# A change to a kernel

A Trainium2 kernel in raw Bass. Each change is traced through the code before it is run; then its result is given, and at the end why.

## The inputs

From the reference program:

~~~python
D_MODEL = 1024
BATCH = 1
SEQ = 512
DEPTH = 1
HEAD_DIM = 64
D_ATTN = D_MODEL // 2
D_RWKV = D_MODEL - D_ATTN
D_MIX = D_ATTN + D_RWKV
N_ATTN_HEADS = D_ATTN // HEAD_DIM
N_RWKV_HEADS = D_RWKV // HEAD_DIM
DILATED_BRANCHES = ((128, 1), (512, 4), (2048, 16))
Q_BLOCK = 128
LORA_DECAY = 32
LORA_AAA = 32
LORA_MV = 32
LORA_GATE = 96
D_FF = 4 * D_MODEL
NORM_EPS = 1e-6
GN_EPS = 64e-5
N_SHIFT = 3 * D_RWKV + LORA_DECAY + LORA_AAA + LORA_GATE
N_COLS_FIRST = 3 * D_ATTN + N_SHIFT
N_COLS_REST = N_COLS_FIRST + LORA_MV
N_ATTN_HEADS_2 = 8
ATTN_WIDTH = N_ATTN_HEADS_2 * HEAD_DIM
POOL_WIDTH = D_MODEL - ATTN_WIDTH
POOL_WINDOWS = (2, 4, 8, 16)
N_POOL_GROUPS = len(POOL_WINDOWS)
POOL_GROUP = POOL_WIDTH // N_POOL_GROUPS
IN_WIDTH = 3 * ATTN_WIDTH + POOL_WIDTH
MOBA_BLOCK = 256
MOBA_TOPK = 3
QUERY_CHUNK = 32
D_FF_2 = 4 * D_MODEL
EPS = 1e-6
_drawn_inputs = setup_inputs
def setup_inputs(seed=0):
    out = dict(first_inputs(seed))
    for name, value in second_inputs(seed + 1).items():
        if name != "x":
            out[name + "_2"] = value
    return out
def setup_inputs(seed=0):
    import zlib
    import numpy as np
    out = dict(_drawn_inputs(seed))
    spreads = {}
    factors = {'decay_up': 4.921,
     'aaa_a0': 3.62,
     'gn_w': 3.133,
     'gn_b': 8.0,
     'norm_mix_2': 7.107,
     'pool_scale_2': 21.851,
     'norm_mlp_2': 19.055,
     'norm_final_2': 7.401}
    for name, (base, spread) in spreads.items():
        noise = np.random.default_rng([zlib.crc32(name.encode()), seed]).standard_normal(out[name].shape)
        drawn = base * np.exp(spread * noise) if base else spread * noise
        out[name] = __import__('jax').numpy.asarray(drawn.astype(out[name].dtype))
    for name, factor in factors.items():
        out[name] = (out[name] * factor).astype(out[name].dtype)
    return out
~~~

## The kernel

This version passes the check below. Parts that the changes do not touch are left out, as marked.

~~~python
from contextlib import ExitStack
import numpy as np
import concourse.bass as bass
from concourse import mybir
F32 = mybir.dt.float32
F32R = mybir.dt.float32r
I32 = mybir.dt.int32
ALU = mybir.AluOpType
ACT = mybir.ActivationFunctionType
AX = mybir.AxisListType.X
P = 128
S = 512
TT = S // P
D = 1024
KT = D // P
# ... lines 16 to 24 left out
GW = 256
# ... lines 26 to 44 left out
def program(nc, a, out):
    with ExitStack() as ctx:
# ... lines 47 to 65 left out
        w_raw = sb("w_raw", [P, 2, KT, GW])
# ... lines 67 to 81 left out
        tmp = sb("tmp", [P, 4, S])
# ... lines 83 to 86 left out
        with ExitStack() as s:
            r = held(s)
            h_hi = r("h_hi", [P, KT, S], F32R)
            h_lo = r("h_lo", [P, KT, S], F32R)
# ... lines 91 to 170 left out
        block_hi = w_hi[:, :, :, :].rearrange("q s k n -> q (s k n)")
        block_lo = w_lo[:, :, :, :].rearrange("q s k n -> q (s k n)")
        S1, S2, S4 = by_rows(hn_odd[:, 0:S]), by_rows(hn_odd[:, S:2 * S]), by_rows(rstd[:, :])
# ... lines 174 to 203 left out
        sm = {n: sem(n) for n in names}
        w_in = [sem("w_in_even"), sem("w_in_odd")]
# ... lines 206 to 218 left out
        G_LORA, G_RKV, G_QK1, G_V1, G_OUT1, G_FFN1 = 0, 1, 7, 11, 13, 17
        T_LORA, T_RKV, T_QK1, T_V1, T_OUT1, T_FFN1 = 0, 2, 14, 22, 26, 34
        G_U2, G_IN2, G_OUT2, G_FFN2 = 49, 51, 57, 61
# ... lines 222 to 224 left out
        RKV = (4, 0, 8, 6, 2, 10)
        PREP_IN = (G_RKV + 3, G_RKV + 5, G_QK1 + 1, G_QK1 + 3)
        N_MIX1, N_FFN1, N_MIX2, N_FFN2 = range(4)
        S_MIX1, S_FFN1, S_MIX2, S_FFN2, S_FINAL = 0, 4, 12, 20, 24
        Q_FFN1, Q_MIX2, Q_FFN2, Q_FINAL = 0, 12, 24, 32
# ... lines 230 to 238 stand in the diff
            return (T_FFN1, T_FFN2)[b] + 16 * q + 2 * u
        def square_at(b, q, u):
            return 32 * b + 8 * q + 2 * u
        def done(g):
# ... lines 243 to 254 stand in the diff
        def region(b, q, u, n):
            tile = tile_at(b, q, u)
            return ps[:, 4 + n if u % 2 else (tile + n) % 4, 0:2 * P]
        def half_slot(b, q, u, j, n):
            return tmp[:, 2 * (u % 2) + j, 2 * P * n:2 * P * (n + 1)]
# ... lines 260 to 263 left out
        def landed(g):
            twice = (G_IN2 + n for n, (kind, p) in enumerate(IN2) if kind == "qk")
            return 16 * (g // 2 + 1 + sum(t <= g and t % 2 == g % 2 for t in twice))
# ... lines 267 to 278 left out
        def _(sp):
            def load(g, src, i=None, per=0, n=GW):
                if not (i is None and g < 2):
                    sp.wait_ge(sm["w_lo_ready"], at(g - 1, i, per))
                sp.dma_start(w_raw[:, g % 2, :, 0:n], src.rearrange("(k p) n -> p k n", p=P))\
                    .then_inc(w_in[g % 2], 16)
            def load_x(c):
                sp.dma_start(xn[:, c, :], a["x"][0, rows(c), :]).then_inc(x_in[c], 16)
            def load_gain(dst, src):
                sp.dma_start(dst, src.broadcast_to([P, D])).then_inc(sm["gain_loaded"], 16)
# ... lines 289 to 295 left out
            for name, (row, n) in PAGE.items():
                if name.startswith("mu"):
                    start = {"mu": 0, "mu_wa": 1536, "mu_ag": 1568}[name]
                    src = a["mu_shift"][0, start:start + n * P].rearrange("(k p) -> k p", p=P)
                elif name == "r_k":
                    src = a[name].rearrange("o h n -> (o h n)").rearrange("(k p) -> k p", p=P)
                else:
                    src = a[name][0].rearrange("(k p) -> k p", p=P)
                sp.dma_start(page[row:row + n, :], src).then_inc(sm["page_loaded"], 16)
# ... lines 305 to 307 left out
            for m, src, row in ((0, "decay_up", 0), (1, "aaa_up", 32), (2, "gate_up", 32)):
                lines = a[src].shape[1]
                sp.wait_ge(sm["consts_built"], 2)
                sp.dma_start(lora_up[row:row + lines, m, :], a[src][0]).then_inc(sm["lora_loaded"], 16)
            for n in range(1, 6):
                load_rkv(n)
            with sp.Fori(0, 2) as i:
                load(G_QK1, w1[:, bass.ds(i * 512, GW)], i, 2)
# ... lines 316 to 330 stand in the diff
                load(G_OUT1 + c, a["w_out"][0][:, cols_of(c)])
                if c == 2:
                    sp.wait_ge(sm["y_ready"], NB)
                    load_gain(gpost, a["norm_mix_post"][0:1, :])
                    for t in range(TT):
                        load_x(t)
                    load_gain(gpre, a["norm_ffn_pre"][0:1, :])
            def gains_mix2():
                sp.wait_ge(sm["squared"], 4 + 2 * HT)
                load_gain(gpost, a["norm_ffn_post"][0:1, :])
                load_gain(gpre, a["norm_mix_2"][0:1, :])
# ... lines 342 to 348 stand in the diff
            for n, (kind, p) in enumerate(IN2):
                g = G_IN2 + n
                if kind == "v":
                    load(g, w2[:, 1024 + p * GW:1024 + (p + 1) * GW])
                else:
                    sp.wait_ge(sm["w_lo_ready"], g - 1)
                    for k in range(2):
                        columns = slice(k * 512 + p * P, k * 512 + (p + 1) * P)
                        sp.dma_start(w_raw[:, g % 2, :, k * P:(k + 1) * P], w2[:, columns].rearrange("(k q) n -> q k n", q=P))\
                            .then_inc(w_in[g % 2], 16)
            for n in range(4):
                g, half, columns = G_OUT2 + n, (n + 1) % 2, slice(n // 2 * 512, n // 2 * 512 + 512)
                sp.wait_ge(sm["w_lo_ready"], g - 1)
                sp.dma_start(wide(w_raw, g), a["w_out_2"][0][half * 512:(half + 1) * 512, columns].rearrange("(k q) n -> q k n", q=P))\
# ... lines 363 to 369 stand in the diff
            sp.wait_ge(sm["stored"], 16 * TT)
        @blk.tensor
        def _(pe):
            mm = nc.tensor.matmul
            def product(g, tile, banks, hb, hi, lo, first=True, last=True, i=None, per=0, tper=0, between=None,
                        lower=None):
                pe.wait_ge(sm["w_lo_ready"], at(g + 1, i, per))
                for j in range(2):
                    if first and not (i is None and tile + j < 4):
                        pe.wait_ge(sm["tile_evacuated"], at(tile + j - 3, i, tper))
                    o = ps[:, banks[j], :]
                    for k in range(KT):
                        if lower is not None and j == 0:
                            pe.wait_ge(sm["hlo_ready"], lower + k + 1)
                        whi = w_hi[:, g % 2, k, j * P:(j + 1) * P]
                        wlo = w_lo[:, g % 2, k, j * P:(j + 1) * P]
                        mm(o, whi, hi[:, hb + k, :], start=first and k == 0, stop=False)
                        mm(o, whi, lo[:, hb + k, :], start=False, stop=False)
                        m = mm(o, wlo, hi[:, hb + k, :], start=False, stop=last and k == KT - 1)
                    m.then_inc(sm["mm_done"], 1)
                    if between is not None and j == 0:
                        between()
            def product_loop(g, tile, n, between=None, lower=None):
                with pe.Fori(0, n) as i:
                    for c in range(2):
                        product(g + c, tile + 2 * c, [(tile + 2 * c + j) % 4 for j in range(2)], 0, h_hi, h_lo,
                                i=i, per=2, tper=4, between=between and (lambda: between(i, c)),
                                lower=lower if c == 0 else None)
            def product_natural(g, tile):
                for c in range(2):
                    pe.wait_ge(sm["w_lo_ready"], g + c + 1)
                    for b in range(2):
                        t = tile + 2 * c + b
                        pe.wait_ge(sm["tile_evacuated"], t - 3)
                        for q in range(2):
                            o = ps[:, t % 4, q * GW:(q + 1) * GW]
                            tok = slice((2 * b + q) * P, (2 * b + q + 1) * P)
                            for k in range(KT):
                                whi, wlo = w_hi[:, (g + c) % 2, k, :], w_lo[:, (g + c) % 2, k, :]
# ... lines 409 to 412 left out
            def row_product(o, tok, g, hb, hi, lo, first, last, own=True, ks=range(KT)):
                for k in ks:
                    whi, wlo = w_hi[:, g % 2, k, :], w_lo[:, g % 2, k, :]
# ... lines 416 to 419 left out
            def natural_group(g, tile, hb, hi, lo, first=True, last=True, i=None, per=0, tper=0):
                pe.wait_ge(sm["w_lo_ready"], at(g + 1, i, per))
                for b in range(2):
                    if first:
                        pe.wait_ge(sm["tile_evacuated"], at(tile + b - 3, i, tper))
# ... lines 425 to 428 left out
            def turn_rows(n, c):
# ... lines 430 to 432 left out
                for k in range(KT):
                    m = nc.tensor.transpose(ps[:, 4 + 2 * (c % 2) + k // 4, k % 4 * P:(k % 4 + 1) * P],
                                            hn[c % 2][:, k * P:(k + 1) * P], ident[:, :])
                    if k % 4 == 3:
                        m.then_inc(sm["rows_turned"], 1)
            def last_pair(n, g, tile, part):
                for c, late in ((0, 0), (1, 0), (0, 1), (1, 1), (2, 0), (3, 0), (2, 1), (3, 1)):
                    if c == 0:
                        pe.wait_ge(sm["w_lo_ready"], g + late + 1)
                    if not late:
                        pe.wait_ge(sm["tile_evacuated"], tile + c - 3)
# ... lines 444 to 452 left out
            def half_tokens(n, o, w, half):
                for k in range(KT):
# ... lines 455 to 457 left out
                    whi, wlo = w(w_hi, k), w(w_lo, k)
                    mm(o[:, tok], whi, h_hi[:, k, tok], start=k == 0, stop=False)
                    mm(o[:, tok], whi, h_lo[:, k, tok], start=False, stop=False)
                    m = mm(o[:, tok], wlo, h_hi[:, k, tok], start=False, stop=k == KT - 1)
                return m
            def first_tiles(n, g, tile):
                for half in range(2):
                    for c in range(2):
                        pe.wait_ge(sm["w_lo_ready"], g + c + 1)
# ... lines 467 to 469 left out
                                pe.wait_ge(sm["tile_evacuated"], t - 3)
# ... lines 471 to 476 left out
                                turn_rows(n, 3)
            H_NORM = (H_MIX1, H_FFN1, H_MIX2, H_FFN2)
            def seven_products(b, q, u):
                g, tile, n = group(b, q, u), tile_at(b, q, u), seventh(b, q, u)
                low, high = slice(0, 2 * P), slice(2 * P, 4 * P)
# ... lines 482 to 532 stand in the diff
                    pe.wait_ge(sm["w_lo_ready"], g + 1)
                    for ks in (range(0, 6), range(6, 8)):
                        pe.wait_ge(sm["squared"], squares + ks[-1] + 1)
                        for c in range(TT):
                            if c % 2 == 0 and ks[0] == 0:
                                pe.wait_ge(sm["tile_evacuated"], tile + c // 2 - 3)
# ... lines 539 to 546 left out
            def out_pair(n, g, tile):
                last_pair(n, g, tile, lambda c, late: row_product(
                    ps[:, (tile + c) % 4, late * GW:(late + 1) * GW], rows(c), g + late, 0, h_hi, h_lo, True, True))
# ... lines 550 to 554 left out
            pe.wait_ge(sm["w_lo_ready"], 1)
# ... lines 556 to 581 left out
            def bonus_sum(p):
                pe.wait_ge(sm["bonus_in"], p + 1)
                mm(ps[:, 6, :], ones64[:, :], tmp[:, 1, :], start=True, stop=True).then_inc(sm["bonus_sum"], 1)
# ... lines 585 to 595 left out
            def after(name, count):
                if count > 0:
                    pe.wait_ge(sm[name], count)
# ... lines 599 to 603 left out
            def gram(i, src, done):
                for p in range(HP):
                    for e, c in ((0, 0), (1, 1), (0, 1), (1, 0)):
                        m = mm(ps[half[c], 2 + e, p * P:(p + 1) * P], src[half[e], p, tok(i, c)], kr[half[e], p, :, tok(i, c)],
                               start=True, stop=True)
                        if p == HP - 1 and c != e:
                            m.then_inc(sm[done], 1)
# ... lines 611 to 815 left out
            pe.wait_ge(sm["tile_evacuated"], T_OUT1)
# ... lines 817 to 862 left out
                    pe.wait_ge(sm["tile_evacuated"], T_IN2 + 2 * IN2.index(("qk", p)) + 2)
# ... lines 864 to 876 left out
                    pe.wait_ge(sm["tile_evacuated"], T_IN2 + 2 * IN2.index(("v", p // 2)) + 2)
# ... lines 878 to 902 left out
            def channels(n, base):
                g, tile = G_IN2 + n, T_IN2 + 2 * n
                pe.wait_ge(sm["w_lo_ready"], g + 1)
                for j in range(2):
                    pe.wait_ge(sm["tile_evacuated"], tile + j - 3)
                    o = ps[:, (tile + j) % 4, :]
                    for k in range(KT):
                        whi, wlo = (w[:, g % 2, k, j * P:(j + 1) * P] for w in (w_hi, w_lo))
# ... lines 911 to 922 left out
                        pe.wait_ge(sm["tile_evacuated"], tile + c // 2 - 3)
# ... lines 924 to 930 left out
            def mixed_step(o, c, g, hi, lo, k, first, last):
                whi, wlo = wide(w_hi, g)[:, k, :], wide(w_lo, g)[:, k, :]
# ... lines 933 to 941 left out
            def in_and_attention():
# ... lines 943 to 952 left out
                pe.wait_ge(sm["w_lo_ready"], g + 1)
                pe.wait_ge(sm["hlo_ready"], H_OUT2 + HP)
                for c in range(TT):
                    pe.wait_ge(sm["tile_evacuated"], T_OUT2 + c - 3)
# ... lines 957 to 963 left out
                pe.wait_ge(sm["w_lo_ready"], g + 1)
# ... lines 965 to 981 left out
        def _(act):
            af = nc.scalar.activation
            def split(g, i=None, per=0, n=GW):
                act.wait_ge(w_in[g % 2], at(landed(g), i, 8 * per))
                if not (i is None and g < 2):
                    act.wait_ge(sm["mm_done"], at(done(g - 1), i, 2 * per))
                af(w_hi[:, g % 2, :, 0:n], w_raw[:, g % 2, :, 0:n], ACT.Copy).then_inc(sm["w_hi_ready"], 1)
            def evacuate(g, j, tile, dst, i=None, per=0, func=ACT.Copy, scale=1.0, bank=None):
                act.wait_ge(sm["mm_done"], at(done(g) + j + 1, i, 2 * per))
                af(dst, ps[:, tile % 4 if bank is None else bank, :], func, scale=scale).then_inc(sm["tile_evacuated"], 1)
            def part(src, c, g):
                act.drain()
                af(hn[c % 2][:, 0:src.shape[-1]], src, ACT.Square, accum_out=ssq[:, c, g:g + 1]).then_inc(sm["part_squared"], 1)
# ... lines 995 to 1005 left out
            def upper(n, c):
                for b in range(2):
                    act.wait_ge(sm["rows_turned"], 8 * n + 2 * c + b + 1)
                    af(h_hi[:, 4 * b:4 * b + 4, rows(c)], by_k(ps[:, 4 + 2 * (c % 2) + b, :]), ACT.Copy).then_inc(sm["hhi_ready"], 1)
            roots = [0]
            def split_freed(n, g):
                act.wait_ge(w_in[g % 2], landed(g))
                act.wait_ge(sm["slot_free"], n)
                af(w_hi[:, g % 2, :, :], w_raw[:, g % 2, :, :], ACT.Copy).then_inc(sm["w_hi_ready"], 1)
            def norm_pair(n, g, last, twice):
# ... lines 1016 to 1031 left out
                    second_root(n, 2)
                split(g + 1)
                if twice:
                    second_root(n, 3)
                upper(n, 2)
# ... lines 1037 to 1043 stand in the diff
                block_upper(b, q, u, A11, w_raw[:, g % 2, :, 0:P], 2).then_inc(sm["wb_hi"], 1)
# ... lines 1045 to 1053 stand in the diff
                act.wait_ge(sm["squared"], at_ + j + 1)
                af(half_slot(b, q, u, j, n), region(b, q, u, 0), ACT.Copy).then_inc(sm["u_ready"], 1)
            def rest(b, q, u):
                act.wait_ge(sm["mm_done"], done(group(b, q, u)) + A22 + 1)
                af(half_slot(b, q, u, 1, 0), region(b, q, u, 0), ACT.Relu)
# ... lines 1059 to 1076 stand in the diff
                    act.wait_ge(sm["t_sum"], 3 * b + count)
                else:
                    act.wait_ge(sm["t_pool"], 2 * b + count)
                af(th[:, (1, 0, 2, 3)[n]], src, ACT.Copy).then_inc(sm["t_hi"], 1)
            def down_upper(g, half):
                act.wait_ge(w_in[g % 2], landed(g))
                act.wait_ge(sm["mm_done"], done(g - 1) + 2 * half + 2)
                k = slice(KH * half, KH * (half + 1))
                m = af(w_hi[:, g % 2, k, :], w_raw[:, g % 2, k, :], ACT.Copy)
# ... lines 1086 to 1105 stand in the diff
                    down_upper(group(b, q, 4), 0)
# ... lines 1107 to 1147 stand in the diff
                        if c < 2:
                            split(g + c + 2)
                        if c == 3:
                            upper_a(b, q + 1, 0)
                            upper_sum(b, q + 1, 0, SUM2)
                            upper_sum(b, q + 1, 0, SUM1)
                        for j in range(2):
                            if q == 3:
                                act.wait_ge(sm["tile_evacuated"], tile + 2 * c + j + 1)
                                for t in (2 * j, 2 * j + 1):
                                    part((yw, xn)[b][:, t, cols_of(c)], t, c)
                            elif q == 0 and b == 0:
                                act.wait_ge(sm["mm_done"], done(g + c) + j + 1)
                                af(yw[:, 2 * j:2 * j + 2, cols_of(c)], two(ps[:, (tile + 2 * c + j) % 4, :]), ACT.Copy)\
                                    .then_inc(sm["tile_evacuated"], 1)
# ... lines 1163 to 1171 left out
            split(G_LORA, n=160)
# ... lines 1173 to 1180 left out
            af(par[:, 0:PAGE_ROWS], ps[:, 3, 0:PAGE_ROWS], ACT.Copy).then_inc(sm["par_ready"], 1)
            for j in range(2):
                act.wait_ge(sm["mm_done"], j + 1)
                act.wait_ge(sm["consts_built"], 2)
                af(zraw[:, j, 1:S + 1], ps[:, j, :], ACT.Copy).then_inc(sm["tile_evacuated"], 1)
# ... lines 1186 to 1188 left out
            def lora(p):
# ... lines 1190 to 1192 left out
                af(gT[:, p, :], ps[:, 6, :], ACT.Copy).then_inc(sm["lora_evacuated"], 1)
            def norm_square(p):
# ... lines 1195 to 1199 left out
                af(hsq[:, 0, :], tmp[:, 0, :], ACT.Square).then_inc(sm["kk_sq"], 1)
# ... lines 1201 to 1231 left out
            def natural_v(g, tile):
                for c in range(2):
                    split(g + c + 1)
                    for b in range(2):
                        act.wait_ge(sm["mm_done"], done(g + c) + b + 1)
                        af(Vn[:, 2 * b:2 * b + 2, c * GW:(c + 1) * GW],
                           ps[:, (tile + 2 * c + b) % 4, :].rearrange("p (t n) -> p t n", t=2), ACT.Copy)\
                            .then_inc(sm["tile_evacuated"], 1)
# ... lines 1240 to 1284 left out
            def weights(m):
                n, e = m // 2, m % 2
                w = (n % TT + 1) * P
                at_ = m // 8 * 8 + e * TT + n % TT
# ... lines 1289 to 1394 left out
                        .then_inc(sm["tile_evacuated"], 1)
# ... lines 1396 to 1433 left out
                act.wait_ge(sm["tile_evacuated"], tile + c + 1)
# ... lines 1435 to 1442 left out
            act.wait_ge(sm["tile_evacuated"], T_OUT2 + 4)
# ... lines 1444 to 1447 left out
                act.wait_ge(sm["tile_evacuated"], T_OUT2 + 4 + c + 1)
# ... lines 1449 to 1452 left out
                act.wait_ge(sm["tile_evacuated"], tile + c + 1)
# ... lines 1454 to 1456 left out
        def _(dve):
            v = nc.vector
            def split(g, i=None, per=0, n=GW):
                dve.wait_ge(sm["w_hi_ready"], at(g + 1, i, per))
                v.tensor_tensor(w_lo[:, g % 2, :, 0:n], w_raw[:, g % 2, :, 0:n], w_hi[:, g % 2, :, 0:n].bitcast(F32),
                                ALU.subtract).then_inc(sm["w_lo_ready"], 1)
            def lower(h, k, src):
                dve.wait_ge(sm["hhi_ready"], h + k + 1)
                v.tensor_tensor(h_lo[:, k, :], src, h_hi[:, k, :].bitcast(F32), ALU.subtract).then_inc(sm["hlo_ready"], 1)
            def inverse(at_, count):
                dve.wait_ge(sm["sd_ready"], count)
# ... lines 1468 to 1472 left out
            def lower_rows(n, c):
                for b in range(2):
                    dve.wait_ge(sm["hhi_ready"], H_NORM[n] + 2 * c + b + 1)
                    v.tensor_tensor(h_lo[:, 4 * b:4 * b + 4, rows(c)], by_k(ps[:, 4 + 2 * (c % 2) + b, :]),
                                    h_hi[:, 4 * b:4 * b + 4, rows(c)].bitcast(F32), ALU.subtract).then_inc(sm["hlo_ready"], 1)
            H_NORM = (H_MIX1, H_FFN1, H_MIX2, H_FFN2)
            def sums_ready(count, parts):
                dve.wait_ge(sm["part_squared"], count)
# ... lines 1481 to 1483 left out
            def norm_twice(n, g, sums, last):
# ... lines 1485 to 1505 left out
                split(g + 1)
# ... lines 1507 to 1509 left out
            def norm_once(n, g, sums, last):
# ... lines 1511 to 1517 left out
                split(g)
                lower_rows(n, 0)
                lower_rows(n, 1)
                last(2)
                normed(2)
                last(3)
                normed(3)
# ... lines 1525 to 1542 stand in the diff
                if step < 3:
                    dve.wait_ge(sm["u_ready"], 3 * seventh(b, q, u) + step + 1)
                else:
                    dve.drain()
                o = half_slot(b, q, u, j, half)
                v.tensor_tensor(o, o, region(b, q, u, r), ALU.add).then_inc(sm["c_added"], 1)
            def square_low(b, q, u, j):
                at_ = square_at(b, q, u) + j
                dve.wait_ge(sm["a_ready"], at_ + 1)
                dve.wait_ge(sm["square_f32"], at_ + 1)
                v.tensor_tensor(a_lo[:, 2 * u + j, :], hsq[:, j, :], a_hi[:, 2 * u + j, :].bitcast(F32), ALU.subtract)\
                    .then_inc(sm["squared"], 1)
            def sums_t():
                def banks(k):
                    return [(slice(c * P, (c + 1) * P), by_k(ps[:, 4 + 2 * c + k, :])) for c in range(2)]
                for tok, o in banks(1):
                    m = v.tensor_tensor(tf2[:, 0, :, tok], o, h_hi[:, 0:KH, 2 * P + tok.start:2 * P + tok.stop].bitcast(F32),
                                        ALU.subtract)
                m.then_inc(sm["t_sum"], 1)
                for tok, o in banks(0):
                    v.tensor_tensor(tf1[:, 0, :, tok], o, h_hi[:, 0:KH, tok].bitcast(F32), ALU.subtract)
                dve.drain()
                v.tensor_tensor(tf1[:, 0], tf1[:, 0], h_lo[:, 0:KH, 0:2 * P].bitcast(F32), ALU.subtract).then_inc(sm["t_sum"], 1)
                dve.drain()
                for tok, o in banks(1):
                    m = v.tensor_tensor(tf1[:, 1, :, tok], o, tf1[:, 0, :, tok], ALU.subtract)
                m.then_inc(sm["t_sum"], 1)
            def lower_t(b, n):
                src, at_ = ((tf1[:, 1], 1), (tf1[:, 0], 0), (tf2[:, 0], 2), (tf2[:, 1], 3))[n]
# ... lines 1572 to 1625 stand in the diff
                    for c in range(4 if q < 3 else 2):
                        if c == 3:
                            for n in (A11, SUM2, SUM1):
                                lower_block(b, q + 1, 0, n)
# ... lines 1630 to 1632 left out
                        if c < 2:
                            split(g + c + 2)
# ... lines 1635 to 1643 left out
            split(G_LORA, n=160)
# ... lines 1645 to 1649 left out
            split(G_RKV)
# ... lines 1651 to 1701 left out
            def prep_normed(p):
# ... lines 1703 to 1707 left out
                v.tensor_tensor(tmp[:, 2, :], tmp[:, 0, :], nrm, ALU.mult).then_inc(sm["kk_ready"], 1)
            def prep_last(p):
# ... lines 1710 to 1712 left out
                v.tensor_tensor(kap[:, p, :], tmp[:, 2, :], eE, ALU.mult).then_inc(sm["prep_done"], 1)
            def shift_tile(g, j):
                tile = T_RKV + 2 * (g - G_RKV) + j
                dve.wait_ge(sm["tile_evacuated"], tile + 1)
# ... lines 1717 to 1719 left out
                dve.wait_ge(sm["tile_evacuated"], j + 1)
# ... lines 1721 to 1914 left out
            def window(g):
                dve.wait_ge(sm["tile_evacuated"], T_U2 + g + 1)
                v.tensor_copy(upad[:, 0, 16:16 + S], uT[:, g, :])
                dve.drain()
                for s in range(g + 1):
                    src, dst = upad[:, s % 2, :], upad[:, (s + 1) % 2, :]
# ... lines 1921 to 1938 left out
                    .then_inc(sm["tile_evacuated"], 1)
# ... lines 1940 to 1947 left out
                    .then_inc(sm["tile_evacuated"], 1)
# ... lines 1949 to 1959 left out
                    .then_inc(sm["tile_evacuated"], 1)
# ... lines 1961 to 1987 left out
                v.tensor_tensor(o, o, ps[:, (T_OUT2 + c) % 4, :], ALU.add).then_inc(sm["tile_evacuated"], 1)
# ... lines 1989 to 1995 left out
                v.tensor_tensor(o, o, ps[:, (T_OUT2 + 4 + c) % 4, :], ALU.add).then_inc(sm["tile_evacuated"], 1)
# ... lines 1997 to 2002 left out
                v.tensor_tensor(o, o, ps[:, (tile + c) % 4, :], ALU.add).then_inc(sm["tile_evacuated"], 1)
# ... lines 2004 to 2006 left out
        def _(pool):
# ... lines 2008 to 2066 left out
            for p in range(HP):
                pool.wait_ge(sm["cum_ready"], p + 1)
                g_.tensor_tensor(lx, tmp[:, 3, :], kap[:, p, :], ALU.subtract).then_inc(sm["lx_ready"], 1)
# ... lines 2070 to 2075 left out
                g_.tensor_tensor(bh[:, p, :], bh[:, p, :], tmp[:, 2, :], ALU.mult).then_inc(sm["prep_pool"], 1)
# ... lines 2077 to 2092 left out
            def first_inverse(i):
# ... lines 2094 to 2098 left out
                g_.tensor_tensor(Rm[i % 2][:, :, :], spread(identc[:, :]), Rm[i % 2][:, :, :], ALU.subtract).then_inc(sm["r0_ready"], 1)
# ... lines 2100 to 2136 left out
            shifted_output(NB - 2)
            shifted_output(NB - 1)
            pool.drain()
            def sums_s(b, q, u):
# ... lines 2141 to 2147 stand in the diff
                g_.tensor_tensor(raw(g, 2), raw(g, 0), raw(g, 2), ALU.subtract).then_inc(sm["s_sum"], 1)
# ... lines 2149 to 2157 stand in the diff
                x = tmp[:, 2 * (u % 2) + j, :]
                g_.tensor_tensor(hsq[:, j, :], x, x, ALU.mult).then_inc(sm["square_f32"], 1)
            def ffn(b, n):
# ... lines 2161 to 2188 stand in the diff
                            sums_s(b, q, u + 2)
                    square_f32(b, q, 3, 0)
                    square_f32(b, q, 3, 1)
            pool.nop().then_inc(sm["squared"], 4)
            ffn(0, N_FFN1)
# ... lines 2194 to 2200 left out
            pool.wait_ge(sm["tile_evacuated"], T_U2 + 1)
# ... lines 2202 to 2230 left out
~~~

## The check

Each version is built for the chip and then run in the instruction-level simulator with its race detector on. The run must end, and the outputs must be finite and agree with the reference within bounds. A version can fail by a data race, a semaphore race, a deadlock, NaN or inf, wrong values, a read of memory that it has not written, or a refusal by the build. The simulator fills memory that was never written with NaN and refuses most reads of bytes that still belong to an earlier tile.

## Change 1, to the kernel above

~~~diff
--- before.py
+++ after.py
@@ -230,9 +230,9 @@
         H_MIX1, H_OUT1, H_FFN1, H_MIX2, H_OUT2, H_FFN2 = (8 * n for n in range(6))
         A11, A12, SUM2, SUM1, SUM3, SUM4, A22 = range(7)
         def seven(q):
-            return range(2 if q == 0 else 0, 4)
+            return range(4 if q else 0)
         def seventh(b, q, u):
-            return 14 * b + (u - 2 if q == 0 else 4 * q - 2 + u)
+            return 12 * b + 4 * (q - 1) + u
         def group(b, q, u):
             return (G_FFN1, G_FFN2)[b] + 8 * q + u
         def tile_at(b, q, u):
@@ -243,12 +243,15 @@
             return 2 * g + 5 * sum(group(b, q, u) < g for b in range(2) for q in range(4) for u in seven(q))
         def block_free(b, q, u, n):
             g = group(b, q, u)
-            if u == seven(q)[0]:
+            if u == 0:
                 return done(g - 1 if n < SUM3 else g)
-            return done(g - 1) + n + 1
-        def blocks(w, n, count=1):
-            at_ = (n + 4) % 8 * S
+            return done(g - 1) + (0 if n == A22 else n + 1)
+        def blocks(w, u, n, count=1):
+            at_ = (n + (u % 2 if n == A22 else 0) + 4) % 8 * S
             return by_rows(w[:, at_:at_ + count * S])
+        def block_at(b, q, u, n):
+            order = (A11, SUM2, SUM1, A22, SUM4) if u == 0 else (A22, A11, SUM2, SUM1, SUM4)
+            return 5 * seventh(b, q, u) + order.index(n) + 1
         def raw(g, part):
             k, j = ((0, 0), (1, 0), (0, 1), (1, 1))[part]
             return w_raw[:, g % 2, KH * k:KH * (k + 1), j * P:(j + 1) * P]
@@ -316,15 +319,19 @@
                 load(G_QK1 + 1, w1[:, bass.ds(i * 512 + GW, GW)], i, 2)
             for c in range(2):
                 load(G_V1 + c, w1[:, 1024 + c * GW:1024 + (c + 1) * GW])
-            def load_ffn(g, up, down, gains):
+            def load_ffn(b, up, down, gains):
                 for q in range(4):
+                    g = group(b, q, 0)
                     for u in range(4):
+                        if q and u > 1:
+                            sp.wait_ge(sm["s_sum"], 4 * seventh(b, q, u - 2) + 4)
                         load(g + u, up[:, q * D + u * GW:q * D + (u + 1) * GW])
                     for c in range(4):
+                        if q and c < 2:
+                            sp.wait_ge(sm["s_sum"], 4 * seventh(b, q, c + 2) + 4)
                         load(g + 4 + c, down[q * D:(q + 1) * D, cols_of(c)])
                         if (q, c) == (3, 1):
                             gains()
-                    g += 8
             load(G_OUT1, a["w_out"][0][:, 0:GW])
             sp.wait_ge(sm["o_turned"], HP)
             for c in range(1, 4):
@@ -342,7 +349,7 @@
             def gain_final():
                 sp.wait_ge(sm["squared"], 4 + 4 * HT)
                 load_gain(gpre, a["norm_final_2"].rearrange("(o d) -> o d", o=1))
-            load_ffn(G_FFN1, a["w_ffn_up"][0], a["w_ffn_down"][0], gains_mix2)
+            load_ffn(0, a["w_ffn_up"][0], a["w_ffn_down"][0], gains_mix2)
             w2 = a["w_in_2"][0]
             for c in range(2):
                 load(G_U2 + c, w2[:, 1536 + c * GW:1536 + (c + 1) * GW])
@@ -363,7 +370,7 @@
                     .then_inc(w_in[g % 2], 16)
             sp.wait_ge(sm["p_turned"], 8 * H)
             load_gain(gpre, a["norm_mlp_2"][0:1, :])
-            load_ffn(G_FFN2, a["w_up_2"][0], a["w_down_2"][0], gain_final)
+            load_ffn(1, a["w_up_2"][0], a["w_down_2"][0], gain_final)
             for c in range(TT):
                 sp.wait_ge(sm["out_ready"], c + 1)
                 sp.dma_start(out[0, rows(c), :], xn[:, c, :]).then_inc(sm["stored"], 16)
@@ -482,51 +489,47 @@
                 rhs = ((h_hi[:, 0:KH, low], h_lo[:, 0:KH, low]), (h_hi[:, KH:KT, low], h_lo[:, KH:KT, low]),
                        (th[:, 1, :, :], tl[:, 1, :, :]), (th[:, 0, :, :], tl[:, 0, :, :]), (th[:, 2, :, :], tl[:, 2, :, :]),
                        (h_hi[:, KH:KT, high], h_lo[:, KH:KT, high]), (th[:, 3, :, :], tl[:, 3, :, :]))
-                after_tiles = u == seven(q)[0]
                 def one(x, r, begin):
                     hi, lo = rhs[x]
                     o = region(b, q, u, r)
                     for k in range(KH):
-                        whi, wlo = blocks(block_hi, x)[:, k, :], blocks(block_lo, x)[:, k, :]
+                        whi, wlo = blocks(block_hi, u, x)[:, k, :], blocks(block_lo, u, x)[:, k, :]
                         mm(o, whi, hi[:, k, :], start=begin and k == 0, stop=False, skip_group_check=True)
                         mm(o, whi, lo[:, k, :], start=False, stop=False, skip_group_check=True)
                         m = mm(o, wlo, hi[:, k, :], start=False, stop=k == KH - 1, skip_group_check=True)
                     m.then_inc(sm["mm_done"], 1)
                 pe.wait_ge(sm["tile_evacuated"], tile - 3)
-                pe.wait_ge(sm["wb_lo"], 5 * n + 1)
+                pe.wait_ge(sm["wb_lo"], block_at(b, q, u, A11))
                 one(A11, 0, True)
-                if after_tiles:
+                if u == 0:
                     pe.wait_ge(sm["tile_evacuated"], tile - 2)
                 one(A12, 1, True)
-                pe.wait_ge(sm["wb_lo"], 5 * n + 2)
-                if q == 0 and after_tiles:
-                    pe.wait_ge(sm["t_lo"], 4 * b + 1)
+                pe.wait_ge(sm["wb_lo"], block_at(b, q, u, SUM2))
+                if (q, u) == (1, 0):
+                    pe.wait_ge(sm["t_lo"], 4 * b + 4)
                 pe.wait_ge(sm["u_ready"], 3 * n + 1)
                 one(SUM2, 0, False)
-                pe.wait_ge(sm["wb_lo"], 5 * n + 3)
-                if q == 0 and after_tiles:
-                    pe.wait_ge(sm["t_lo"], 4 * b + 2)
-                if after_tiles:
+                pe.wait_ge(sm["wb_lo"], block_at(b, q, u, SUM1))
+                if u == 0:
                     pe.wait_ge(sm["tile_evacuated"], tile - 1)
                 one(SUM1, 2, True)
-                pe.wait_ge(sm["wb_lo"], 5 * n + 4)
-                if q == 0 and after_tiles:
-                    pe.wait_ge(sm["t_lo"], 4 * b + 3)
+                pe.wait_ge(sm["w_lo_ready"], g + 1)
                 pe.wait_ge(sm["u_ready"], 3 * n + 2)
                 one(SUM3, 0, False)
-                pe.wait_ge(sm["wb_lo"], 5 * n + 5)
-                if after_tiles:
+                pe.wait_ge(sm["wb_lo"], block_at(b, q, u, SUM4))
+                if u == 0:
                     pe.wait_ge(sm["tile_evacuated"], tile)
                 one(SUM4, 3, True)
-                pe.wait_ge(sm["w_lo_ready"], g + 1)
-                if q == 0 and after_tiles:
-                    pe.wait_ge(sm["t_lo"], 4 * b + 4)
+                pe.wait_ge(sm["wb_lo"], block_at(b, q, u, A22))
                 pe.wait_ge(sm["u_ready"], 3 * n + 3)
                 one(A22, 0, False)
             def ffn(b, n, after_norm):
                 for q in range(4):
                     if q == 0:
                         first_tiles(n, group(b, 0, 0), tile_at(b, 0, 0))
+                        for u in (2, 3):
+                            t = tile_at(b, 0, u)
+                            product(group(b, 0, u), t, [(t + j) % 4 for j in range(2)], 0, h_hi, h_lo)
                     for u in seven(q):
                         seven_products(b, q, u)
                     g, tile, squares = group(b, q, 4), tile_at(b, q, 4), 4 + square_at(b, q, 0)
@@ -1037,7 +1040,7 @@
                 upper(n, 3)
             def block_upper(b, q, u, n, src, count=1):
                 act.wait_ge(sm["mm_done"], block_free(b, q, u, n + count - 1))
-                return af(blocks(block_hi, n, count), src, ACT.Copy)
+                return af(blocks(block_hi, u, n, count), src, ACT.Copy)
             def upper_a(b, q, u):
                 g = group(b, q, u)
                 act.wait_ge(w_in[g % 2], landed(g))
@@ -1045,9 +1048,11 @@
             def upper_sum(b, q, u, n):
                 act.wait_ge(sm["s_sum"], 4 * seventh(b, q, u) + {SUM1: 1, SUM2: 2, SUM3: 3, SUM4: 4}[n])
                 src = {SUM1: S1, SUM2: S2, SUM3: raw(group(b, q, u), 2), SUM4: S4}[n]
-                block_upper(b, q, u, n, src).then_inc(sm["wb_hi"], 1)
+                block_upper(b, q, u, n, src).then_inc(sm["w_hi_ready" if n == SUM3 else "wb_hi"], 1)
             def upper_a22(b, q, u):
-                block_upper(b, q, u, A22, raw(group(b, q, u), 3)).then_inc(sm["w_hi_ready"], 1)
+                g = group(b, q, u)
+                act.wait_ge(w_in[g % 2], landed(g))
+                block_upper(b, q, u, A22, raw(g, 3)).then_inc(sm["wb_hi"], 1)
             def copied(b, q, u, step):
                 at_, (product, j, n) = square_at(b, q, u), ((A11, 0, 0), (SUM2, 0, 1), (SUM3, 1, 1))[step]
                 act.wait_ge(sm["mm_done"], done(group(b, q, u)) + product + 1)
@@ -1059,18 +1064,16 @@
             def positive(b, q, u, j):
                 if j == 0:
                     act.wait_ge(sm["c_added"], 4 * seventh(b, q, u) + 4)
-                    af(tmp[:, 2 * (u % 2), :], tmp[:, 2 * (u % 2), :], ACT.Relu).then_inc(sm["tile_evacuated"], 1)
+                    o = tmp[:, 2 * (u % 2), :]
                 else:
                     o = half_slot(b, q, u, 1, 1)
-                    af(o, o, ACT.Relu).then_inc(sm["tile_evacuated"], 1)
-            def square(u, j):
+                af(o, o, ACT.Relu).then_inc(sm["tile_evacuated"], 1)
+            def square_high(u, j):
+                act.drain()
                 af(a_hi[:, 2 * u + j, :], tmp[:, 2 * (u % 2) + j, :], ACT.Square).then_inc(sm["a_ready"], 1)
             def first_up(b, u, j):
-                at_ = square_at(b, 0, u) + j
-                act.wait_ge(sm["squared"], at_ + 1)
-                evacuate(group(b, 0, u), j, tile_at(b, 0, u) + j, tmp[:, 2 * u + j, :], func=ACT.Relu)
-                act.drain()
-                square(u, j)
+                act.wait_ge(sm["squared"], square_at(b, 0, u) + j + 1)
+                evacuate(group(b, 0, u), j, tile_at(b, 0, u) + j, tmp[:, 2 * (u % 2) + j, :], func=ACT.Relu)
             def upper_t(b, n):
                 src, count = ((tf1[:, 1], 3), (tf1[:, 0], 2), (tf2[:, 0], 1), (tf2[:, 1], 2))[n]
                 if n < 2:
@@ -1086,20 +1089,17 @@
                 if half:
                     m.then_inc(sm["w_hi_ready"], 1)
             def up(b, q, u):
-                first = u == seven(q)[0]
-                if first:
+                if u == 0:
+                    upper_a22(b, q, u)
                     upper_sum(b, q, u, SUM3)
                 else:
-                    upper_a22(b, q, u)
                     rest(b, q, u - 1)
+                    if u < 3:
+                        upper_a22(b, q, u + 1)
                 copied(b, q, u, 0)
-                if first:
+                if u == 0:
                     upper_sum(b, q, u, SUM4)
-                    upper_a22(b, q, u)
-                else:
-                    positive(b, q, u - 1, 0)
-                    act.drain()
-                    square(u - 1, 0)
+                    upper_a22(b, q, u + 1)
                 if u < 3:
                     upper_a(b, q, u + 1)
                 else:
@@ -1107,41 +1107,45 @@
                 copied(b, q, u, 1)
                 if u < 3:
                     upper_sum(b, q, u + 1, SUM2)
-                if first and q == 0:
-                    upper_t(b, 3)
-                if not first:
-                    positive(b, q, u - 1, 1)
+                if u:
+                    positive(b, q, u - 1, 0)
                 if u < 3:
                     upper_sum(b, q, u + 1, SUM1)
                 else:
                     down_upper(group(b, q, 4), 1)
-                if not first:
-                    act.drain()
-                    square(u - 1, 1)
+                if u:
+                    positive(b, q, u - 1, 1)
                 copied(b, q, u, 2)
+                if u:
+                    square_high(u - 1, 0)
                 if u < 3:
                     upper_sum(b, q, u + 1, SUM3)
                     upper_sum(b, q, u + 1, SUM4)
+                if u:
+                    square_high(u - 1, 1)
             def ffn(b):
-                first_up(b, 0, 0)
-                upper_t(b, 0)
-                upper_t(b, 1)
-                first_up(b, 0, 1)
-                upper_a(b, 0, 2)
-                upper_sum(b, 0, 2, SUM2)
-                upper_sum(b, 0, 2, SUM1)
-                upper_t(b, 2)
-                first_up(b, 1, 0)
-                first_up(b, 1, 1)
+                for u in range(4):
+                    if u:
+                        split(group(b, 0, u + 1))
+                    for j in range(2):
+                        first_up(b, u, j)
+                        if u == 1:
+                            upper_t(b, j)
+                        if u == 2:
+                            upper_t(b, 2 + j)
+                            if j:
+                                act.wait_ge(sm["t_lo"], 4 * b + 4)
+                        if u or j:
+                            square_high(u - 1 + j, 1 - j)
                 for q in range(4):
                     for u in seven(q):
                         up(b, q, u)
-                    rest(b, q, 3)
-                    positive(b, q, 3, 0)
-                    positive(b, q, 3, 1)
-                    act.drain()
-                    square(3, 0)
-                    square(3, 1)
+                    if q:
+                        rest(b, q, 3)
+                        positive(b, q, 3, 0)
+                        positive(b, q, 3, 1)
+                        square_high(3, 0)
+                    square_high(3, 1)
                     g, tile = group(b, q, 4), tile_at(b, q, 4)
                     split(g + 1)
                     for c in range(4 if q < 3 else 2):
@@ -1525,18 +1529,17 @@
                 split(g + 1)
                 lower_rows(n, 2)
                 lower_rows(n, 3)
-            def block_lower(n, src, count=1):
-                return v.tensor_tensor(blocks(block_lo, n, count), src, blocks(block_hi, n, count).bitcast(F32), ALU.subtract)
+            def block_lower(u, n, src, count=1):
+                return v.tensor_tensor(blocks(block_lo, u, n, count), src, blocks(block_hi, u, n, count).bitcast(F32), ALU.subtract)
             def lower_block(b, q, u, n):
-                g, at_ = group(b, q, u), 5 * seventh(b, q, u)
-                if n == A22:
+                g = group(b, q, u)
+                src = {A11: w_raw[:, g % 2, :, 0:P], SUM1: S1, SUM2: S2, SUM3: raw(g, 2), SUM4: S4, A22: raw(g, 3)}[n]
+                if n == SUM3:
                     dve.wait_ge(sm["w_hi_ready"], g + 1)
-                    block_lower(n, raw(g, 3)).then_inc(sm["w_lo_ready"], 1)
-                    return
-                order = (A11, SUM2, SUM1, SUM3, SUM4)
-                dve.wait_ge(sm["wb_hi"], at_ + order.index(n) + 1)
-                src = {A11: w_raw[:, g % 2, :, 0:P], SUM1: S1, SUM2: S2, SUM3: raw(g, 2), SUM4: S4}[n]
-                block_lower(n, src, 2 if n == A11 else 1).then_inc(sm["wb_lo"], 1)
+                    block_lower(u, n, src).then_inc(sm["w_lo_ready"], 1)
+                else:
+                    dve.wait_ge(sm["wb_hi"], block_at(b, q, u, n))
+                    block_lower(u, n, src, 2 if n == A11 else 1).then_inc(sm["wb_lo"], 1)
             def added(b, q, u, step):
                 n, j, half, r = ((A12, 0, 0, 1), (SUM1, 0, 1, 2), (SUM3, 1, 1, 2), (SUM4, 0, 1, 3))[step]
                 dve.wait_ge(sm["mm_done"], done(group(b, q, u)) + n + 1)
@@ -1572,54 +1575,54 @@
                 dve.wait_ge(sm["t_hi"], 4 * b + n + 1)
                 v.tensor_tensor(tl[:, at_], src, th[:, at_].bitcast(F32), ALU.subtract).then_inc(sm["t_lo"], 1)
             def up(b, q, u):
-                first = u == seven(q)[0]
-                if first:
+                if u == 0:
+                    lower_block(b, q, u, A22)
                     lower_block(b, q, u, SUM3)
                     lower_block(b, q, u, SUM4)
-                else:
-                    lower_block(b, q, u, A22)
+                elif u < 3:
+                    lower_block(b, q, u + 1, A22)
                 added(b, q, u, 0)
-                if first:
-                    lower_block(b, q, u, A22)
-                else:
-                    square_low(b, q, u - 1, 0)
+                if u == 0:
+                    lower_block(b, q, u + 1, A22)
                 if u < 3:
                     lower_block(b, q, u + 1, A11)
                     lower_block(b, q, u + 1, SUM2)
                 added(b, q, u, 1)
-                if first and q == 0:
-                    lower_t(b, 3)
                 if u < 3:
                     lower_block(b, q, u + 1, SUM1)
+                added(b, q, u, 2)
+                if u < 3:
+                    lower_block(b, q, u + 1, SUM3)
                 else:
                     split(group(b, q, 4))
-                added(b, q, u, 2)
-                if not first:
-                    square_low(b, q, u - 1, 1)
-                if u < 3:
-                    lower_block(b, q, u + 1, SUM3)
+                if u:
+                    square_low(b, q, u - 1, 0)
                 added(b, q, u, 3)
                 if u < 3:
                     lower_block(b, q, u + 1, SUM4)
+                if u:
+                    square_low(b, q, u - 1, 1)
             def add_rows(dst, tile, g, j, columns):
                 dve.wait_ge(sm["mm_done"], done(g) + j + 1)
                 o = dst[:, 2 * j:2 * j + 2, columns]
                 v.tensor_tensor(o, o, two(ps[:, (tile + j) % 4, :]), ALU.add).then_inc(sm["tile_evacuated"], 1)
             def ffn(b):
                 sums_t()
-                lower_t(b, 0)
-                lower_t(b, 1)
-                for n in (A11, SUM2, SUM1):
-                    lower_block(b, 0, 2, n)
-                square_low(b, 0, 0, 0)
-                square_low(b, 0, 0, 1)
-                lower_t(b, 2)
-                square_low(b, 0, 1, 0)
-                square_low(b, 0, 1, 1)
+                for u in range(4):
+                    if u:
+                        split(group(b, 0, u + 1))
+                    for j in range(2):
+                        if u == 1:
+                            lower_t(b, j)
+                        if u == 2:
+                            lower_t(b, 2 + j)
+                        if u or j:
+                            square_low(b, 0, u - 1 + j, 1 - j)
                 for q in range(4):
                     for u in seven(q):
                         up(b, q, u)
-                    square_low(b, q, 3, 0)
+                    if q:
+                        square_low(b, q, 3, 0)
                     square_low(b, q, 3, 1)
                     g, tile = group(b, q, 4), tile_at(b, q, 4)
                     split(g + 1)
@@ -2141,7 +2144,7 @@
                 g, n = group(b, q, u), seventh(b, q, u)
                 pool.wait_ge(w_in[g % 2], landed(g))
                 if n:
-                    pool.wait_ge(sm["wb_lo"], 5 * n - 2)
+                    pool.wait_ge(sm["wb_lo"], block_at(*before(b, q, u), SUM1))
                 g_.tensor_tensor(S1, raw(g, 2), raw(g, 3), ALU.add).then_inc(sm["s_sum"], 1)
                 pool.drain()
                 g_.tensor_tensor(S2, S1, raw(g, 0), ALU.subtract).then_inc(sm["s_sum"], 1)
@@ -2149,9 +2152,13 @@
             def last_sum(b, q, u):
                 g, n = group(b, q, u), seventh(b, q, u)
                 if n:
-                    pool.wait_ge(sm["wb_lo"], 5 * n)
+                    pool.wait_ge(sm["wb_lo"], block_at(*before(b, q, u), SUM4))
                 pool.drain()
                 g_.tensor_tensor(S4, raw(g, 1), S2, ALU.subtract).then_inc(sm["s_sum"], 1)
+            def before(b, q, u):
+                if u:
+                    return b, q, u - 1
+                return (b, q - 1, 3) if q > 1 else (b - 1, 3, 3)
             def square_f32(b, q, u, j):
                 pool.wait_ge(sm["tile_evacuated"], tile_at(b, q, u) + j + 1)
                 pool.wait_ge(sm["squared"], square_at(b, q, u) + j + 3)
@@ -2161,28 +2168,23 @@
                 pool.wait_ge(sm["t_sum"], 3 * b + 1)
                 t3, t4 = tf2[:, 0], tf2[:, 1]
                 g_.tensor_tensor(t3, t3, h_lo[:, 0:KH, 2 * P:4 * P].bitcast(F32), ALU.subtract).then_inc(sm["t_pool"], 1)
-                pool.wait_ge(sm["rows_turned"], 8 * n + 8)
-                sums_s(b, 0, 2)
-                last_sum(b, 0, 2)
                 square_f32(b, 0, 0, 0)
-                square_f32(b, 0, 0, 1)
                 pool.wait_ge(sm["t_sum"], 3 * b + 3)
                 g_.tensor_tensor(t4, h_hi[:, KH:KT, 0:2 * P].bitcast(F32), tf1[:, 1], ALU.subtract)
                 pool.drain()
                 g_.tensor_tensor(t4, t4, h_lo[:, KH:KT, 0:2 * P].bitcast(F32), ALU.add).then_inc(sm["t_pool"], 1)
-                square_f32(b, 0, 1, 0)
-                square_f32(b, 0, 1, 1)
-                for q in range(4):
-                    if q:
-                        sums_s(b, q, 0)
-                        last_sum(b, q, 0)
-                    for u in seven(q):
-                        first = u == seven(q)[0]
-                        if first:
-                            sums_s(b, q, u + 1)
+                square_f32(b, 0, 0, 1)
+                for u in range(1, 4):
+                    square_f32(b, 0, u, 0)
+                    square_f32(b, 0, u, 1)
+                for q in range(1, 4):
+                    sums_s(b, q, 0)
+                    last_sum(b, q, 0)
+                    sums_s(b, q, 1)
+                    for u in range(4):
                         if u < 3:
                             last_sum(b, q, u + 1)
-                        if not first:
+                        if u:
                             square_f32(b, q, u - 1, 0)
                             square_f32(b, q, u - 1, 1)
                         if u < 2:
~~~

### Trace

1. The diff in order.
   - `seven(q)` is now empty for q=0 and 0..3 otherwise. `seventh` is 12b+4(q-1)+u.
   - `block_free`, `blocks` and the new `block_at`: A22 alternates between two 512-column blocks of `w_hi`/`w_lo`.
   - SP: `load_ffn(b, ...)` adds `s_sum` waits before some `w_raw` loads.
   - PE: A22 waits on `wb_lo`, SUM3 on `w_lo_ready`. The q=0 groups u=2,3 become plain `product`.
   - ACT: A22 signals `wb_hi`, SUM3 signals `w_hi_ready`. `square_high` now drains. `first_up`, `up` and `ffn` are reordered.
   - DVE: `lower_block`, `up` and `ffn` follow the same order.
   - Pool: `before`, new `wb_lo` waits, q=0 squares in a loop, and the `rows_turned` wait removed.

2. Counts. `done(g)` adds 5 for each earlier seven-group, and `seven` feeds both it and the PE loop, so q=0 contributes 2 per group and q=1..3 contribute 7. `seventh` runs 0..11 for b=0 and 12..23 for b=1. `square_at` is unchanged: q=0 yields 8 squares from the `ffn` loop and each later q yields 8, so 32 per b. The order of calls is (0,0), (0,1), (1,0) up to (3,0) in the loop, then (3,1). Counts agree.

3. Does `wb_lo` arrive in the order of `block_at`? For u=0, DVE issues A11, SUM2, SUM1 at c==3, then A22 and SUM4 in `up`: 1,2,3,4,5. For u=1, `up(0)` issues A22, A11, SUM2, SUM1, SUM4: 6..10. For u=2 and u=3, `elif u < 3` gives A22 first in `up(u-1)`. ACT issues `upper_a22(0)`, SUM4(0), `upper_a22(1)`, `upper_a(1)`, SUM2, SUM1, SUM4, the same order. Closed.

4. Block positions: A11,A12,SUM2,SUM1 sit at 4,5,6,7, SUM3,SUM4 at 0,1, and A22 at 2 (u even) or 3 (u odd). A22(0) waits `done(g)`, so the last down group (slot 0, positions 0..3) is finished. A22(1) waits `done(g-1)`, the same point. A22(2) reuses position 2 and waits `done` of group u=1, which includes all seven products of u=0. A22(3) does likewise for u=1. The down group with g odd takes positions 4..7: `down_upper` waits `done(g-1)+2` (A11,A12) and +4 (SUM2,SUM1), matching PE order. `split(g+1)` for slot 0 waits for all seven. Free on every reuse.

5. Can a load overwrite `w_raw` while it is read? For q=1, u=2 the slot held u=0. The load waits `w_lo_ready` ≥ g-1, which is SUM3 of u=0 lowered. DVE lowered A11 and A22 before it, and each followed its ACT read. Pool's last read, `raw(g, 1)` in `last_sum`, is covered by `s_sum` ≥ 4·0+4. The down loads c=0,1 wait for u=2,3 in the same manner. Later loads replace plain groups. Closed by the added waits.

6. S1, S2, S4 reuse. `sums_s(u)` waits `block_at(before, SUM1)`, at 3 after u=0 and 4 after later u. SUM2 is lowered earlier, and `last_sum` of the previous u precedes on Pool with a drain before the S2 write. `last_sum` waits SUM4, value 5n. For (1,1,0), `before` gives (0,3,3), value 60. Is the removed `rows_turned` wait missed? `sums_s(b,1,0)` waits for group g's load, whose `w_lo_ready` wait follows down splits that in turn follow the q=0 products on PE, after the last transpose. Closed.

7. PSUM. T_FFN1=34. u=0 of q=1 has tile 50, banks 2,3,0,1, with waits 47,48,49,50 before the first write of each. u=1 takes banks 4..7. u=2 (tile 54) waits 51, which is `positive(0,0)`, after `rest(0)` on ACT and `c_added` of all four adds. u=3 waits 53, `positive(1,0)`. Down tiles wait 55, `positive(2,0)`. The q=0 `product` calls at tiles 38..41 wait 35..38, each one evacuation of the bank reused. Closed.

8. Splits in q=0: ACT and DVE both split groups 19,20,21 at u=1,2,3, then 22 by `split(g + 1)`. `split(19)` waits `done(18)`, group 17 complete. Group 21 waits for 19. Each slot is free and each is split once.

9. `tmp` reuse: `first_up(2,0)` overwrites `tmp[:, 0]` after `squared` ≥ 5, that is (0,0) squared by DVE, whose input from Pool and `a_ready` from ACT imply that both reads of the slot ended. `copied` keeps the same two-back rule. `hsq` waits index+3, also two back. `square_high` drains before reading the ReLU result, as the same-engine hazard requires.

10. Deadlock in the q=0 phase? ACT at u=2,j=1 waits `t_lo` ≥ 4. DVE before `lower_t(b, 3)` needs `square_low(1,1)`, hence `square_high(1,1)`, issued by ACT at u=2,j=0, and Pool's `square_f32(1,1)`, needing `squared` ≥ 6, that is (0,1). Pool's t4 needs `sums_t` and stands behind `square_f32(0,0)`, which needs ACT's `first_up(0,0)`. No cycle.

11. Deadlock in `up`? For u=1, ACT's `rest(0)` needs A22 of u=0, fed by `wb_lo` 4 and `copied(0,2)`. `upper_a22(2)` needs a load gated by SUM3(0) and `last_sum(0)`, both earlier. `copied(2,0)` needs (0,0) squared, in DVE's `up(1)` after `added(1,2)`. Pool issues `last_sum(2)` before it, waiting on SUM4(1), which DVE issued in `up(0)`. For u=3, `split(group(b, q, 4))` follows both `down_upper` halves, which need their load and SUM1 of u=3. The chain always points backward.

12. The `th`/`tl` operands: PE waits `t_lo` ≥ 4b+4 before SUM2 of (1,0), covering all four. Where `tf1` and `tf2` live is left out. The new wait before `square_high(2,0)` suggests a share with the upper `a_hi` slots, which it protects. DVE now runs `square_low(0,0)` before `lower_t(b, 0)`, so an overlap of `tf1` with the first `a_lo` slots would break, but no printed line shows one.

13. No fault follows from the printed lines. The riskiest new access is the early reload of `w_raw` once SUM3 has been lowered. It is closed by `sp.wait_ge(sm["s_sum"], 4 * seventh(b, q, u - 2) + 4)` with DVE's A22-before-SUM3 order. The residual risk is the unseen placement of `tf1`. The forecast is a pass.

Verdict before the run: it passes the check (chance of passing: 80 in 100).

### Result

The version passed the check. It also gave the right result on a Trainium2 chip.

## Why change 1 passed

A near version failed with a data race:

~~~text
RaceCondition: Single-core race (core 0)
WRITE(w_raw) without proper synchronization with prior op READ(w_raw) which is Activation instruction #323, but this WRITE is only synchronized with Activation instructions through #320. The current op is SDMA packets on HWDGE queue of SP (qSPDynamicHW) engines 0,1,2,3,4,5,6,7,8,9,10,11,12,13,14,15 (#53 on engine 0).
Prior Instruction I-11685 : ACT Activation wait:S[mm_done]>=50 out=[dt.float32r@w_hi_set+1024:[[4096, 128], [1, 512]]] in=[dt.float32@w_raw_set+3200:[[4096, 128], [256, 4], [1, 128]], 0, 1, 0] func=ActivationFunctionType.Copy  update:S[wb_hi]++1
[cut]
~~~

From that version to this one (the hunks that bear on the fault; 4 others are left out):

~~~diff
--- before.py
+++ after.py
@@ -251,5 +251,5 @@
             return by_rows(w[:, at_:at_ + count * S])
         def block_at(b, q, u, n):
-            order = (A11, SUM2, SUM1, SUM4, A22) if u == 0 else (A22, A11, SUM2, SUM1, SUM4)
+            order = (A11, SUM2, SUM1, A22, SUM4) if u == 0 else (A22, A11, SUM2, SUM1, SUM4)
             return 5 * seventh(b, q, u) + order.index(n) + 1
         def raw(g, part):
@@ -1087,4 +1091,5 @@
             def up(b, q, u):
                 if u == 0:
+                    upper_a22(b, q, u)
                     upper_sum(b, q, u, SUM3)
                 else:
@@ -1095,5 +1100,5 @@
                 if u == 0:
                     upper_sum(b, q, u, SUM4)
-                    upper_a22(b, q, u)
+                    upper_a22(b, q, u + 1)
                 if u < 3:
                     upper_a(b, q, u + 1)
@@ -1574,7 +1577,7 @@
             def up(b, q, u):
                 if u == 0:
+                    lower_block(b, q, u, A22)
                     lower_block(b, q, u, SUM3)
                     lower_block(b, q, u, SUM4)
-                    lower_block(b, q, u, A22)
                 elif u < 3:
                     lower_block(b, q, u + 1, A22)
~~~

The change moves the `w_lo_ready` signal from A22 to SUM3, and SP reloads the `w_raw` slot on that count. Every other reader of the slot must therefore be finished or separately waited for.

On ACT, `upper_a22(b, q, u)` now stands before `upper_sum(b, q, u, SUM3)` for u=0. On DVE, A22 is lowered before SUM3. When SUM3's lowering counts, ACT's and DVE's reads of `raw(g, 3)` are over.

The near version signalled on SUM3 too, but issued A22 of u=0 after SUM3, the first copy and SUM4. In its message `w_raw_set+3200` is 2048+1024+128: slot 1, k=4, column 128, which is `raw(g, 3)` of group 25. The output offset 1024 is block 2, and `mm_done`>=50 is `done(25)`. Activation #323 is three after #320, which fits SUM3 as the last ordered read. The writer is likely the load of group 27, gated by `w_lo_ready` >= 26.

The added `s_sum` waits order Pool's `raw(g, 1)` read in `last_sum`, not ACT's read. A version with the new order but without them was not run. In the kernel before the change A22's lowering, issued after SUM3 and SUM4, gave `w_lo_ready` itself.

The deciding rule, a write ordered after every earlier read, comes from the message.

The trace in hindsight. The forecast was right. Step 5 decided it: SUM3's count gates the reload, A22's reads precede it, and `s_sum` covers Pool. Step 3 supplied the A22-first order on both engines.

Step 2 is false in "q=1..3 contribute 7": only the up groups u=0..3 add 7, and the four down groups of each q add 2. Its conclusion stands, since the formula and the PE loop agree.

Step 12 left open where `tf1` lies and guessed at a share between `tf` buffers and `a_hi`. The pass, in the simulator and on the chip, shows no harm from the new order of `square_low(0,0)` and `lower_t(b, 0)`; the placement itself stays unprinted.

To carry over. When a buffer-free signal moves from the last reader of a buffer to an earlier one, list every other read of that buffer on every engine and find, for each, the queue position or the separate wait that puts it before the refill.
